# A change to a kernel

A Trainium2 kernel in raw Bass. Each change is traced through the code before it is run; then its result is given, and at the end why.

## The inputs

From the reference program:

~~~python
D_MODEL = 1024
BATCH = 1
SEQ = 512
DEPTH = 2
CTX_LEN = 256
GRID_W = 64
BLOCK = 128
WINDOW = 128
ROPE_BASE = 10000.0
EPS = 1e-6
N_MOD = 6
D_FF = 4 * D_MODEL
A_HEADS = 4
A_HEAD_DIM = D_MODEL // 8
A_WIDTH = A_HEADS * A_HEAD_DIM
A_GATES = 4 * A_HEADS
B_HEADS = 8
B_KV_HEADS = 2
B_HEAD_DIM = D_MODEL // 16
B_WIDTH = B_HEADS * B_HEAD_DIM
B_KV_WIDTH = B_KV_HEADS * B_HEAD_DIM
AB_IN = 4 * A_WIDTH + A_GATES + B_WIDTH + 2 * B_KV_WIDTH
AB_OUT = A_WIDTH + B_WIDTH
C_HEADS = 8
C_KV_HEADS = 2
C_HEAD_DIM = D_MODEL // 8
C_WIDTH = C_HEADS * C_HEAD_DIM
C_KV_WIDTH = C_KV_HEADS * C_HEAD_DIM
C_IN = C_WIDTH + 2 * C_KV_WIDTH
D_MIX = D_MODEL
HEAD_DIM = 64
A_WIDTH_2 = A_HEADS * HEAD_DIM
A_CHUNK = 128
B_DK = 64
B_DV = 64
B_WIDTH_2 = B_HEADS * B_DV
B_CONV = 4
B_CHUNK = 64
C_HEADS_2 = 4
C_DK = 32
C_DV = 64
C_KEY = C_HEADS_2 * C_DK
C_WIDTH_2 = C_HEADS_2 * C_DV
C_RANK = 16
C_TAU = 16.0
C_CHUNK = 64
D_FF_2 = 2816
ALPHA = (2.0 * DEPTH) ** 0.25
EPS_2 = 1e-5
def setup_inputs(seed=0):
    out = dict(first_inputs(seed))
    for name, value in second_inputs(seed + 1).items():
        if name != "x":
            out[name + "_2"] = value
    return out
def setup_inputs(seed=0):
    import zlib
    import numpy as np
    out = dict(_drawn_inputs(seed))
    spreads = {}
    factors = {'norm1_g': 3.129,
     'mlstm_norm_g': 8.0,
     'swa_q_norm_g': 8.0,
     'swa_k_norm_g': 8.0,
     'swa_sink': 8.0,
     'c_q_norm_g': 8.0,
     'c_k_norm_g': 8.0,
     'sgu_ln_g_2': 8.0,
     'sgu_ln_b_2': 57.543,
     'sgu_b_2': 3.502,
     'gdn_norm_g_2': 2.838,
     'gla_gate_b_2': 8.0,
     'gla_norm_g_2': 5.131}
    for name, (base, spread) in spreads.items():
        noise = np.random.default_rng([zlib.crc32(name.encode()), seed]).standard_normal(out[name].shape)
        drawn = base * np.exp(spread * noise) if base else spread * noise
        out[name] = __import__('jax').numpy.asarray(drawn.astype(out[name].dtype))
    for name, factor in factors.items():
        out[name] = (out[name] * factor).astype(out[name].dtype)
    return out
~~~

## The kernel

This version passes the check below. Parts that the changes do not touch are left out, as marked.

~~~python
from contextlib import ExitStack
import numpy as np
import concourse.bass as bass
from concourse import mybir
F32 = mybir.dt.float32
F32R = mybir.dt.float32r
ALU = mybir.AluOpType
ACT = mybir.ActivationFunctionType
AX = mybir.AxisListType.X
P = 128
D = 1024
KD = D // P
CTX = 256
SEQ = 512
TOK = CTX + SEQ
# ... lines 16 to 39 left out
SHARED = [("ident", 128), ("ones", 128), ("blk64", 128), ("neg_ge", 128), ("neg_le", 128)]
# ... lines 41 to 50 left out
SHARED_AT, N_SHARED = offsets(SHARED)
FIRST_AT, N_FIRST = offsets(FIRST)
SECOND_AT, N_SECOND = offsets(SECOND)
def consts():
# ... lines 55 to 57 left out
    a["ones"] = np.ones((P, P))
# ... lines 59 to 75 left out
    return [np.concatenate([np.asarray(a[n], np.float32) for n, _ in group], 1) for group in (SHARED, FIRST, SECOND)]
def rope_tables(head_dim):
# ... lines 78 to 82 left out
    reps = P // ang.shape[0]
# ... lines 84 to 106 left out
def stream():
# ... lines 108 to 119 left out
    for l in range(2):
        for f in ("f", None, "g"):
# ... lines 122 to 128 left out
            else:
                s += mlp_stream([f"{f}1_{l}", f"{f}3_{l}"], f"{f}2_{l}", FF2, PARTS[2], 2)
# ... lines 131 to 136 left out
        self.sem = sem
# ... lines 138 to 147 left out
        self.bank, self.ready, self.who, self.freed, self.reuse = bank, ready, who, freed, reuse
# ... lines 149 to 153 left out
        bank = self.first + self.n % (8 - self.first)
# ... lines 155 to 159 left out
def program(nc, xT_d, vec_d, shared_d, first_d, second_d, gup_d, sguw_d, sgub_d, crow_d, ada_d, w_d, out_d):
    with ExitStack() as ctx:
# ... lines 162 to 165 left out
        def with_rounded(name, shape):
            at = -(-nc.sbuf_base // 32) * 32
            return (ctx.enter_context(nc.sbuf_tensor(name, shape, F32)),
                    nc.alloc_sbuf_tensor_at(name + "_r", shape, F32R, offset=at))
        XH = ctx.enter_context(nc.sbuf_tensor("XH", [P, 2 * KD, TOK], F32))
        X, H = XH[:, 0:KD, :], XH[:, KD:2 * KD, :]
# ... lines 172 to 177 left out
        con = sb("con", N_SHARED)
# ... lines 179 to 183 left out
        PS = ctx.enter_context(nc.psum_tensor("PS", [P, 8, 512], F32))
        def V(name, i=0, n=1):
            return vec[:, VOFF[name][0] + i:VOFF[name][0] + i + n]
        def C(name, i=0, n=P):
            if name in SHARED_AT:
                return con[:, SHARED_AT[name] + i:SHARED_AT[name] + i + n]
            at = FIRST_AT[name] if name in FIRST_AT else SECOND_AT[name]
            return con2[:, at + i:at + i + n]
# ... lines 192 to 215 left out
        dve_step = signal("dve_step")
# ... lines 217 to 281 left out
        def first_mean_pe(pe):
            pe.wait_ge(part_sum.sem, part_sum.next("pe"))
            pe.matmul(PS[:, 1, :], C("ones"), scratch[:], start=True, stop=True).then_inc(first_mean.sem, 1)
        def row_sums_pe(pe, t):
            if t["sums"] == "mean":
# ... lines 287 to 289 left out
                pe.matmul(PS[:, 1, :], C("ones"), scratch[:], start=True, stop=False)
                pe.wait_ge(tile_acc.sem, tile_acc.next("pe", KD - 2))
                pe.matmul(PS[:, 0, :], C("ones"), sq_buf(t, 0, lo, hi), start=True, stop=False)
                pe.wait_ge(evac["dve"].sem, o.freed)
                pe.matmul(PS[:, 1, :], C("ones"), X[:, t["m"], lo:hi], start=False, stop=True).then_inc(sum_ready.sem, 1)
                pe.wait_ge(tile_sq.sem, tile_sq.next("pe", KD))
                pe.matmul(PS[:, 0, :], C("ones"), sq_buf(t, t["m"], lo, hi), start=False, stop=True).then_inc(sum_ready.sem, 1)
                return
            n = len(t["segs"])
            for i, (lo, hi) in enumerate(t["segs"]):
                pe.wait_ge(tile_acc.sem, tile_acc.at("pe", (KD - 3) * n + i))
                pe.matmul(PS[:, i, 0:hi - lo], C("ones"), sq_buf(t, 0, lo, hi), start=True, stop=False)
            for i, (lo, hi) in enumerate(t["segs"]):
                pe.wait_ge(tile_sq.sem, tile_sq.at("pe", (KD - 1) * n + i))
                pe.matmul(PS[:, i, 0:hi - lo], C("ones"), sq_buf(t, t["m"], lo, hi), start=False, stop=True).then_inc(sum_ready.sem, 1)
# ... lines 305 to 496 left out
        def ftile(rhs, segs, who, ev, kt=KD, post=None, late=None):
            return dict(mode="F", n=1, kt=kt, segs=segs, rhs=rhs, ev=ev, post=post, late=late, outs=[banks.take(who) for _ in segs],
                        last_slab=planned(kt))
        def ttile(rhs, toks, n, who, ev):
            return dict(mode="T", n=n, kt=KD, segs=[(P * t, P * t + P) for t in toks], rhs=rhs, ev=ev, post=None, late=None,
                        outs=[banks.take(who) for _ in toks], last_slab=planned(KD, n))
# ... lines 503 to 532 left out
        def copy_act(dst, scale=1.0):
            def ev(eng, ps, lo, hi):
                return nc.scalar.activation(dst(lo, hi), ps, ACT.Copy, scale=scale)
            return ev
        def copy_square(dst, sq):
            def ev(eng, ps, lo, hi):
                nc.scalar.activation(dst(lo, hi), ps, ACT.Copy)
# ... lines 540 to 542 left out
        def norm_beside(group, mat, scale, gain, rotate, turn):
            def pe_fn(pe):
                for j, (src, sq, o) in enumerate(group):
# ... lines 546 to 548 left out
                    pe.matmul(PS[:, j, 0:src.shape[-1]], C(mat), sq, start=True, stop=True).then_inc(bn_sum.sem, 1)
                    bn_sum.advance("pe", 1)
            def act_fn(act):
                for j, (src, sq, o) in enumerate(group):
                    act.wait_ge(bn_sum.sem, bn_sum.next("act"))
                    ins = nc.scalar.activation(sq, PS[:, j, 0:src.shape[-1]], ACT.Ln, bias=V("eps1"), scale=scale)
                a_link(act, ins)
                for src, sq, o in group:
                    nc.scalar.activation(sq, sq, ACT.Exp, scale=-0.5).then_inc(bn_std.sem, 1)
# ... lines 558 to 565 left out
        def func_act(dst, func):
            def ev(eng, ps, lo, hi):
                return nc.scalar.activation(dst(lo, hi), ps, func)
            return ev
        def copy_dve(dst):
            def ev(eng, ps, lo, hi):
                return nc.vector.tensor_copy(dst(lo, hi), ps)
            return ev
        def rows_dve_to(pieces, first):
            def ev(eng, ps, lo, hi):
                for dst, at, n in pieces:
                    ins = nc.vector.tensor_copy(dst[0:n, lo - first:hi - first], ps[at:at + n])
# ... lines 578 to 600 left out
        def inverse_roots(act, segs, eps, centred):
            def log(i):
# ... lines 603 to 605 left out
                return nc.scalar.activation(root(i)[:, 0:hi - lo], PS[:, i, 0:hi - lo], ACT.Ln, bias=V(eps), scale=1.0 / D)
            def power(i):
                r = root(i)[:, 0:segs[i][1] - segs[i][0]]
                nc.scalar.activation(r, r, ACT.Exp, scale=-0.5).then_inc(std_ready.sem, 1)
# ... lines 610 to 630 left out
        def first_sums_pe(pe, segs):
            for i, (lo, hi) in enumerate(segs):
                pe.wait_ge(first_acc.sem, first_acc.at("pe", (KD - 2) * len(segs) + i))
                pe.matmul(PS[:, i, 0:hi - lo], C("ones"), tmp_sq[:, 0, lo:hi], start=True, stop=True).then_inc(sum_ready.sem, 1)
# ... lines 635 to 689 left out
        def modulate(l, n):
            def affine(act, k, lo, hi):
                for s, a, b in streams(lo, hi):
                    ins = nc.scalar.activation(H[:, k, a:b], H[:, k, a:b], ACT.Identity,
                                               bias=mods[:, l, s, 24 * n + k:24 * n + k + 1], scale=amul[:, l, s, n, k:k + 1])
                return ins
            return affine
        def layer_norm_affine(name, l):
            def affine(act, k, lo, hi):
                return nc.scalar.activation(X[:, k, lo:hi], H[:, k, lo:hi], ACT.Identity, bias=V(name + "_b", 8 * l + k),
                                            scale=V(name + "_g", 8 * l + k))
# ... lines 701 to 704 left out
        def ada_act(act):
            act.dma_start(con[:], shared_d).then_inc(loaded.sem, 16)
# ... lines 707 to 745 left out
            ins.then_inc(ada_done.sem, 1)
        def ada_dve(dve):
            dve.wait_ge(vec_loaded.sem, 16)
            dve.wait_ge(loaded.sem, 32)
            sum_ready.advance("dve", len(ALL))
            first_squares_dve(dve, ALL)
            dve.wait_ge(std_ready.sem, std_ready.next("dve", len(ALL)))
            for k in range(KD):
                for i, (lo, hi) in enumerate(ALL):
                    nc.vector.tensor_tensor(H[:, k, lo:hi], X[:, k, lo:hi], root(i)[:, 0:hi - lo], ALU.mult).then_inc(norm_ready.sem, 1)
            dve.wait_ge(ada_done.sem, 1)
            for s in range(2):
                v_link(dve, nc.vector.tensor_tensor(mods[:, 0, s, 0:ADA_FIRST],
                                                    PS[:, 6, 0:2 * ADA_FIRST].rearrange("p (m s) -> p m s", s=2)[:, :, s],
                                                    V("ada_b", 0, ADA_FIRST), ALU.add))
                gain(0, s, 0)
        hn_sq, hn_sum = signal("head_squares_ready"), signal("head_sums_ready")
        hn_std, hn_done = signal("head_std_ready"), signal("head_normed")
        HSQ, HRS = 4, 8
        def head_norm(items, at):
            sq = [area(at + 512 * i, 512) for i in range(HSQ)]
            rs = [area(at + 512 * (HSQ + i), 512) for i in range(HRS)]
            per = -(-len(items) // -(-len(items) // HRS))
            def width(it):
                return it[0].shape[-1]
            def act_fn(act):
                for g in range(0, len(items), per):
                    group = range(g, min(g + per, len(items)))
                    for i in group:
                        if i >= HSQ:
                            act.wait_ge(hn_sum.sem, hn_sum.at("act", i - HSQ))
                        nc.scalar.activation(sq[i % HSQ][:, 0:width(items[i])], items[i][0], ACT.Square).then_inc(hn_sq.sem, 1)
                    for i in group:
                        act.wait_ge(hn_sum.sem, hn_sum.at("act", i))
                        if i >= HRS:
                            act.wait_ge(hn_done.sem, hn_done.at("act", i - HRS))
                        it = items[i]
                        ins = nc.scalar.activation(rs[i % HRS][:, 0:width(it)], PS[:, i % 8, 0:width(it)], ACT.Ln, bias=V(it[4]), scale=it[3])
                    a_link(act, ins)
                    for i in group:
                        r = rs[i % HRS][:, 0:width(items[i])]
                        nc.scalar.activation(r, r, ACT.Exp, scale=-0.5).then_inc(hn_std.sem, 1)
                hn_sum.advance("act", len(items))
                hn_done.advance("act", len(items))
            def pe_fn(pe):
                for i, it in enumerate(items):
                    pe.wait_ge(hn_sq.sem, hn_sq.at("pe", i))
                    if i >= 8:
                        pe.wait_ge(hn_std.sem, hn_std.at("pe", i - 8))
                    pe.matmul(PS[:, i % 8, 0:width(it)], C(it[2]), sq[i % HSQ][:, 0:width(it)], start=True, stop=True).then_inc(hn_sum.sem, 1)
                hn_sq.advance("pe", len(items))
                hn_std.advance("pe", len(items))
            def dve_fn(dve):
                for i, (src, dst, _, _, _, gain, extra) in enumerate(items):
                    r = rs[i % HRS][:, 0:src.shape[-1]]
                    dve.wait_ge(hn_std.sem, hn_std.at("dve", i))
                    ins = nc.vector.scalar_tensor_tensor(out=dst, in0=src, scalar=gain, in1=r, op0=ALU.mult, op1=ALU.mult)
                    if extra is not None:
                        v_link(dve, ins)
                        ins = nc.vector.tensor_tensor(dst, dst, extra, ALU.mult)
                    ins.then_inc(hn_done.sem, 1)
                hn_std.advance("dve", len(items))
            return pe_fn, act_fn, dve_fn
# ... lines 809 to 815 stand in the diff
            n = len(units)
            def nk(g):
                return CTX + (g["lat"][1] - g["lat"][0] if g["lat"] else 0)
            def s_all(i, g):
                return PS[:, 2 * (i % 2):2 * (i % 2) + 2, :].rearrange("p a b -> p (a b)")[:, 256:256 + nk(g)]
            def key_tiles(g):
                return list(range(NCT)) + (list(range(g["lat"][0] // P, g["lat"][1] // P)) if g["lat"] else [])
            def col(i, what):
                return small[:, 8 * what + i % 8:8 * what + i % 8 + 1]
            def diag(u):
                return diags[:, P * (u % 3):P * (u % 3) + P]
            def pe_fn(pe):
                for i in range(n + 3):
                    if i < n:
                        g, j = units[i]
                        if i >= 2:
                            pe.wait_ge(at_p.sem, at_p.at("pe", i - 2))
                        ins = pe.matmul(PS[:, 2 * (i % 2), 256:512], g["q"][j], g["k"][j][:, 0:CTX], start=True, stop=True)
                        if g["lat"]:
                            lo, hi = g["lat"]
                            ins = pe.matmul(PS[:, 2 * (i % 2) + 1, 0:hi - lo], g["q"][j], g["k"][j][:, lo:hi], start=True, stop=True)
                        ins.then_inc(at_s.sem, 1)
                    if i >= 6:
                        gi, quarter = (i - 6) // 4, (i - 6) % 4
                        g = groups[gi]
                        kts = key_tiles(g)
                        if quarter == 0:
                            pe.wait_ge(at_tc.sem, at_tc.at("pe", 4 * gi + 3))
                            if gi >= 2:
                                pe.wait_ge(at_oc.sem, at_oc.at("pe", gi - 2))
                        last = gi == len(groups) - 1
                        for t in range(0 if last else len(kts) * quarter // 4, len(kts) if last else len(kts) * (quarter + 1) // 4):
                            ins = pe.matmul(PS[0:g["m"], 6 + gi % 2, :], g["v"](kts[t]), turned[gi % 2][:, t, :],
                                            start=(t == 0), stop=(t == len(kts) - 1))
                        if last or quarter == 3:
                            ins.then_inc(at_o.sem, 1)
                    if 2 <= i < n + 2:
# ... lines 853 to 858 stand in the diff
                        for t in range(len(kts)):
                            turned_ps, p_tile = PS[:, 4 + t // 4, (t % 4) * P:(t % 4) * P + P], probs[u % 3][:, t * P:t * P + P]
                            if by_diagonal:
                                ins = pe.matmul(turned_ps, p_tile, diag(u), start=True, stop=True)
                            else:
                                ins = pe.transpose(turned_ps, p_tile, C("ident"))
                        ins.then_inc(at_t.sem, 1)
                for s_, c_ in ((at_p, n), (at_n, n), (at_tc, n), (at_oc, len(groups))):
                    s_.advance("pe", c_)
            def dve_fn(dve):
                for i in range(n + 1):
                    if i < n:
                        g, j = units[i]
                        dve.wait_ge(at_s.sem, at_s.at("dve", i))
                        for c_, mask in g["masks"]:
                            s_c = s_all(i, g)[:, c_:c_ + P]
                            ins = nc.vector.tensor_tensor(s_c, s_c, C(mask), ALU.add)
                        if g["masks"]:
                            v_link(dve, ins)
                        v_link(dve, nc.vector.tensor_reduce(col(i, 0), s_all(i, g), AX, ALU.max))
                        if g["sinks"]:
                            v_link(dve, nc.vector.tensor_scalar(col(i, 1), col(i, 0), scale, g["sinks"][j], ALU.mult, ALU.max))
                            ins = nc.vector.tensor_scalar(col(i, 2), col(i, 1), -1.0, None, ALU.mult)
                        else:
                            ins = nc.vector.tensor_scalar(col(i, 2), col(i, 0), -scale, None, ALU.mult)
                        ins.then_inc(at_nb.sem, 1)
                    if i >= 1:
                        u = i - 1
                        g, j = units[u]
                        dve.wait_ge(at_p.sem, at_p.at("dve", u))
                        if g["sinks"]:
                            v_link(dve, nc.vector.tensor_tensor(col(u, 3), col(u, 3), col(u, 4), ALU.add))
                        v_link(dve, nc.vector.reciprocal(col(u, 5), col(u, 3)))
                        if by_diagonal:
                            if u >= 3:
                                dve.wait_ge(at_t.sem, at_t.at("dve", u - 3))
                            nc.vector.tensor_scalar(diag(u), C("ident"), col(u, 5), None, ALU.mult).then_inc(at_n.sem, 1)
                        else:
                            nc.vector.tensor_scalar(probs[u % 3][:, 0:nk(g)], probs[u % 3][:, 0:nk(g)], col(u, 5), None,
                                                    ALU.mult).then_inc(at_n.sem, 1)
                at_s.advance("dve", n)
                at_p.advance("dve", n)
                at_t.advance("dve", n)
            def act_fn(act):
                for i in range(n + 4):
                    if i < n:
                        g, j = units[i]
                        act.wait_ge(at_nb.sem, at_nb.at("act", i))
                        if i >= 3:
                            act.wait_ge(at_t.sem, at_t.at("act", i - 3))
                        if g["sinks"]:
                            nc.scalar.activation(col(i, 4), g["sinks"][j], ACT.Exp, bias=col(i, 2))
                        nc.scalar.activation(probs[i % 3][:, 0:nk(g)], s_all(i, g), ACT.Exp, bias=col(i, 2), scale=scale,
                                             accum_out=col(i, 3)).then_inc(at_p.sem, 1)
                    if 2 <= i < n + 2:
                        u = i - 2
                        g, j = units[u]
                        gi = u // 4
                        act.wait_ge(at_t.sem, at_t.at("act", u))
                        if j == 0 and gi >= 2:
                            act.wait_ge(at_o.sem, at_o.at("act", gi - 2))
                        kt = len(key_tiles(g))
                        src = PS[:, 4:6, :].rearrange("p a b -> p (a b)")[:, 0:kt * P].rearrange("p (a b) -> p a b", a=kt)
                        nc.scalar.activation(turned[gi % 2][:, 0:kt, j * P:j * P + P], src, ACT.Copy).then_inc(at_tc.sem, 1)
                    if i == n + 3 or (i >= 10 and (i - 10) % 4 == 0):
                        gi = len(groups) - 1 if i == n + 3 else (i - 10) // 4
                        g = groups[gi]
                        act.wait_ge(at_o.sem, at_o.at("act", gi))
                        g["put"](PS[0:g["m"], 6 + gi % 2, :].rearrange("p (h q) -> p h q", h=4)).then_inc(at_oc.sem, 1)
                at_nb.advance("act", n)
                at_t.advance("act", n)
                at_o.advance("act", len(groups))
            return pe_fn, act_fn, dve_fn
        qa, ka, oa, qb = (area(3072 * i, 4, TOK) for i in range(4))
        kb, gi, gf = area(12288, TOK), area(13056, TOK), area(13824, TOK)
        va = area(14592, 6, 4 * 129).rearrange("p t (h c) -> p t h c", h=4)
        vb = area(17688, 6, P)
        def to(dst):
            return lambda lo, hi: dst[:, lo:hi]
        def values_act(eng, ps, lo, hi):
            return nc.scalar.activation(va[:, lo // P, 0:3, 0:P], ps.rearrange("p (h c) -> p h c", h=3), ACT.Copy)
        def last_values_dve(eng, ps, lo, hi):
            nc.vector.tensor_copy(va[:, lo // P, 3, 0:P], ps[:, 0:P])
            return nc.vector.tensor_copy(vb[:, lo // P, :], ps[:, P:2 * P])
        sqb, sqkb = area(6144, 4, TOK), area(14592, TOK)
        turn_b = area(15360, 512)
        def rotate_b(dve, t, tmp):
            sin = C("sin64", 0, 512)
            for q in range(4):
                to_, of_ = slice(32 * q, 32 * q + 32), slice(32 * (q ^ 1), 32 * (q ^ 1) + 32)
                ins = nc.vector.tensor_tensor(tmp[to_], t[of_], sin[of_], ALU.mult)
            v_link(dve, ins)
            v_link(dve, nc.vector.tensor_tensor(t, t, C("cos64", 0, 512), ALU.mult))
            nc.vector.tensor_tensor(t, t, tmp, ALU.add)
        def ab_plan():
            banks.first = 2
            t = [ftile(x_h, ALL, "dve", rows_dve_to([(gi, 0, 64), (gf, 64, 64)], 0))]
            t.append(ftile(x_h, ALL, "act", copy_square(to(kb), to(sqkb))))
            t += [ftile(x_h, ALL, "act", copy_square(to(qb[:, m, :]), to(sqb[:, m, :]))) for m in range(4)]
            t += [ftile(x_h, ALL, "act", copy_act(to(qa[:, m, :]))) for m in range(4)]
            t += [ftile(x_h, ALL, "act", copy_act(to(ka[:, m, :]), P ** -0.5)) for m in range(4)]
            t += [ftile(x_h, ALL, "act", func_act(to(oa[:, m, :]), ACT.Sigmoid)) for m in range(4)]
            t.append(ttile(x_h, range(NT), 3, "act", values_act))
            t.append(ttile(x_h, range(NT), 2, "dve", last_values_dve))
            banks.first = 0
            ada_over(t, range(0, 48), 3)
            t[-1]["ada_close"] = (0, 16, 40)
            def group(tile, x, sq, gain):
                return norm_beside([(x[:, a:b], sq[:, a:b], o) for (a, b), o in zip(ALL, tile["outs"])], "blk64", 1.0 / 64, gain,
                                   rotate_b, [(x[:, CTX:TOK], turn_b)])
            groups = [group(t[1], kb, sqkb, V("swa_k"))] + [group(t[2 + m], qb[:, m, :], sqb[:, m, :], V("swa_q")) for m in range(4)]
            for i, g in enumerate(groups):
                t[3 + i]["beside_pe"], t[4 + i]["beside_act"], t[4 + i]["beside_dve"] = g
            first_turn = t[4]["beside_dve"]
            def first_dve(dve):
                dve.wait_ge(first_loaded.sem, 16)
                first_turn(dve)
            t[4]["beside_dve"] = first_dve
            t[9]["beside_act"] = lambda act: gates_act(act, t[0]["outs"])
            t[10]["beside_dve"], t[11]["beside_dve"], t[12]["beside_dve"] = gates_sum_dve, gates_max_dve, gates_close_dve
            t[15]["beside_pe"] = gates_pe
            return together(t, 3)
        def residual(l, gate, m):
            def ev(eng, ps, lo, hi):
                for s, a, b in streams(lo, hi):
                    ins = nc.vector.scalar_tensor_tensor(out=X[:, m, a:b], in0=ps[:, a - lo:b - lo],
                                                         scalar=mods[:, l, s, gate + m:gate + m + 1],
                                                         in1=X[:, m, a:b], op0=ALU.mult, op1=ALU.add)
                return ins
            return ev
        def out_plan(l, segs):
            banks.first = 2
            tiles = with_sums([ftile(x_h, segs, "dve", residual(l, 16, m)) for m in range(KD)], "squares")
            banks.first = 0
            return together(tiles, 3 if len(segs) == 2 else 4)
# ... lines 994 to 1037 left out
        F_, g_ = gf[0:64, :], gi[0:64, :]
# ... lines 1039 to 1046 left out
        def gates_act(act, outs):
# ... lines 1048 to 1051 left out
            a_link(act, nc.scalar.activation(T1, T1, ACT.Exp, scale=-1.0))
            nc.scalar.activation(T1, T1, ACT.Ln, bias=V("one")[0:64]).then_inc(gate_act.sem, 1)
        def gates_copy_act(act):
            act.wait_ge(gt_ready.sem, 2)
            nc.scalar.activation(gt, PS[:, 0, 0:384].rearrange("p (t d h) -> p t d h", t=6, d=2)[:, :, :, 0:4], ACT.Copy)
            nc.scalar.activation(emt, PS[:, 1, 0:384].rearrange("p (t d h) -> p t d h", t=6, d=2)[:, :, :, 0:4], ACT.Exp,
                                 scale=-1.0).then_inc(gate_copied.sem, 1)
            act.wait_ge(gate_copied.sem, 1)
        def scan(dve, dst, src, other, op, start):
            v_link(dve, nc.vector.tensor_tensor_scan(dst[0:32, :], src[0:32, :], other[0:32, :], start, op, op))
            v_link(dve, nc.vector.tensor_tensor_scan(dst[32:64, 0:CTX][:, ::-1], src[32:64, 0:CTX][:, ::-1],
                                                     other[32:64, 0:CTX][:, ::-1], start, op, op))
            v_link(dve, nc.vector.tensor_tensor_scan(dst[32:64, CTX:TOK][:, ::-1], src[32:64, CTX:TOK][:, ::-1],
                                                     other[32:64, CTX:TOK][:, ::-1], dst[32:64, 0:1], op, op))
# ... lines 1066 to 1077 left out
        def gates_pe(pe):
            pe.wait_ge(bn_std.sem, bn_std.next("pe", 10))
            pe.wait_ge(gate_rows.sem, 1)
            for t in range(NT):
                ins = pe.transpose(PS[:, 0, 64 * t:64 * t + 64], gi[0:64, P * t:P * t + P], C("ident")[0:64, 0:64])
# ... lines 1083 to 1090 left out
        STEPS = [(i, s) for i, (_, (_, hi)) in enumerate(PASSES) for s in range(hi // P)]
        PASS_END = [max(n for n, (j, _) in enumerate(STEPS) if j == i) for i in range(len(PASSES))]
# ... lines 1093 to 1105 left out
        def mlstm_pe(pe):
# ... lines 1107 to 1124 left out
            for n, (i, s) in enumerate(STEPS):
# ... lines 1126 to 1133 left out
                for d in range(2):
                    a, b, _ = reach(d, s, lo, hi)
# ... lines 1136 to 1141 left out
        def mlstm_act(act):
# ... lines 1143 to 1147 left out
            for n, (i, s) in enumerate(STEPS):
# ... lines 1149 to 1153 left out
                for d in range(2):
                    a, b, q = reach(d, s, lo, hi)
                    bias = gt[:, s, d, h:h + 1]
                    if q is not None:
                        ins = nc.scalar.activation(W_[:, n % WSLOTS, d, q:q + P], diag_buf(d, s), ACT.Exp, bias=bias)
                        a, b = (q + P, b) if d == 0 else (a, q)
                    if b > a:
                        ins = nc.scalar.activation(W_[:, n % WSLOTS, d, a:b], PS[:, d, a:b], ACT.Exp, bias=bias, scale=-1.0)
                ins.then_inc(ml_e.sem, 1)
                if s == 1 and i >= 1:
                    squares(i - 1)
            squares(len(PASSES) - 1)
        def mlstm_dve(dve):
            def diagonals(i):
                dve.wait_ge(ml_g.sem, i + 1)
                lo, hi = PASSES[i][1]
                for s in range(lo // P, hi // P):
                    for d, mask in enumerate(("neg_ge", "neg_le")):
                        q = s * P - lo
                        ins = nc.vector.scalar_tensor_tensor(out=diag_buf(d, s), in0=PS[:, d, q:q + P], scalar=-1.0, in1=C(mask),
                                                             op0=ALU.mult, op1=ALU.add)
                ins.then_inc(ml_diag.sem, 1)
            def divide(i):
                h, (lo, hi) = PASSES[i]
                nt = (hi - lo) // P
                nb = nt // 2
                sums = PS[:, 4:8, :].rearrange("p (d b) (u c) -> p d b u c", d=2, u=2)
                floor = emt[:, lo // P:hi // P, :, h].rearrange("p (b u) d -> p d b u", u=2)
                r = row_div[:, 0:2 * nt].rearrange("p (d b u) -> p d b u", d=2, u=2)
                other = mean[:, 0:hi - lo].rearrange("p (b u c) -> p b u c", u=2, c=P)
                out = head_rows(h, lo, hi)
                dve.wait_ge(ml_p.sem, PASS_END[i] + 1)
                den = sums[:, :, 0:nb, :, P]
                v_link(dve, nc.vector.tensor_tensor(r, den, floor, ALU.max))
                v_link(dve, nc.vector.scalar_tensor_tensor(out=r, in0=den, scalar=-1.0, in1=r, op0=ALU.mult, op1=ALU.max))
                v_link(dve, nc.vector.reciprocal(row_div[:, 0:2 * nt], row_div[:, 0:2 * nt]))
                nc.vector.tensor_tensor(out, sums[:, 0, 0:nb, :, 0:P], r[:, 0].unsqueeze(3).to_broadcast([P, nb, 2, P]), ALU.mult)
                nc.vector.tensor_tensor(other, sums[:, 1, 0:nb, :, 0:P], r[:, 1].unsqueeze(3).to_broadcast([P, nb, 2, P]),
                                        ALU.mult).then_inc(ml_free.sem, 1)
                dve.wait_ge(ml_free.sem, i + 1)
                nc.vector.tensor_tensor(out, out, other, ALU.add).then_inc(ml_h.sem, 1)
            diagonals(0)
            for n, (i, s) in enumerate(STEPS):
                h, (lo, hi) = PASSES[i]
                dve.wait_ge(ml_e.sem, n + 1)
                dve.wait_ge(ml_s.sem, n + 1)
                if n == PASS_END[i] and i + 1 < len(PASSES):
                    diagonals(i + 1)
                for d in range(2):
                    a, b, _ = reach(d, s, lo, hi)
                    w = W_[:, n % WSLOTS, d, a:b]
                    ins = nc.vector.tensor_tensor(w, w, PS[:, 2 + n % 2, a:b], ALU.mult)
                ins.then_inc(ml_w.sem, 1)
                if s == 0 and i >= 1:
                    divide(i - 1)
            divide(len(PASSES) - 1)
        kd = area(3072, 2, TOK)
        dup_ready, dup_copied = signal("keys_doubled"), signal("doubled_keys_copied")
        def mlstm_out_act(act):
            rs = small[:, 136:160]
            a_link(act, nc.scalar.activation(rs, rs, ACT.Ln, bias=V("eps1"), scale=1.0 / P))
            nc.scalar.activation(rs, rs, ACT.Exp, scale=-0.5).then_inc(mo_std.sem, 1)
            act.wait_ge(dup_ready.sem, 1)
            for n in range(2):
                for j, (a, b) in enumerate(ALL):
# ... lines 1219 to 1224 stand in the diff
            ins.then_inc(dup_ready.sem, 1)
# ... lines 1226 to 1231 stand in the diff
                ins.then_inc(mo_t.sem, 1)
        def mlstm_out_dve(dve):
            def put(h):
                dve.wait_ge(mo_t.sem, h + 1)
                for j, (a, b) in enumerate(ALL):
                    nc.vector.scalar_tensor_tensor(out=H[:, h, a:b], in0=PS[:, 2 * h + j, 0:b - a], scalar=V("mlstm_g", h),
                                                   in1=oa[:, h, a:b], op0=ALU.mult, op1=ALU.mult)
            dve.wait_ge(mo_std.sem, 1)
            for h in range(4):
                rows = qa[:, h, :].rearrange("p (t c) -> p t c", c=P)
                nc.vector.tensor_tensor(rows, rows, row_sq[:, h, :].unsqueeze(2).to_broadcast([P, NT, P]), ALU.mult).then_inc(mo_ht.sem, 1)
                if h >= 1:
                    put(h - 1)
            put(3)
        def b_groups():
            out = []
            for blk in range(NT):
                if blk < NCT:
                    lat, masks = None, []
                else:
                    a, b = max(blk - 1, NCT), min(blk + 2, NT)
                    lat = (a * P, b * P)
                    masks = [(CTX + (t - a) * P, m) for t, m in ((blk - 1, "neg_ge"), (blk + 1, "neg_le")) if a <= t < b]
                for kv in range(2):
                    heads = [4 * kv + j for j in range(4)]
                    half = [64 * (h % 2) for h in heads]
                    def put(ps, kv=kv, blk=blk):
                        for par in range(2):
                            ins = nc.scalar.activation(H[64 * par:64 * par + 64, 4 + 2 * kv:6 + 2 * kv, blk * P:blk * P + P],
                                                       ps[:, par::2, :], ACT.Copy)
                        return ins
                    out.append(dict(q=[qb[o:o + 64, h // 2, blk * P:blk * P + P] for h, o in zip(heads, half)],
# ... lines 1264 to 1270 stand in the diff
        sqk, sqq = area(7168, 2, TOK), area(8704, 8, 512)
        turn_c = [area(12800 + 512 * i, 512) for i in range(2)]
        def rotate_c(dve, t, tmp):
            sin = C("sin128", 0, 512)
            nc.vector.tensor_tensor(tmp[0:64], t[64:128], sin[64:128], ALU.mult)
            v_link(dve, nc.vector.tensor_tensor(tmp[64:128], t[0:64], sin[0:64], ALU.mult))
            v_link(dve, nc.vector.tensor_tensor(t, t, C("cos128", 0, 512), ALU.mult))
            nc.vector.tensor_tensor(t, t, tmp, ALU.add)
        def c_plan():
            banks.first = 2
            t = [ftile(x_h, ALL, "act", copy_square(to(kc[:, m, :]), to(sqk[:, m, :]))) for m in range(2)]
            t += [ftile(x_h, LAT, "act", copy_square(to_lat(qc[:, m, :]), to_lat(sqq[:, m, :]))) for m in range(8)]
            t.append(ttile(x_h, range(NT), 2, "act", copy_act(lambda lo, hi: vc[:, lo // P, :])))
            banks.first = 0
            def k_group(m):
                return norm_beside([(kc[:, m, a:b], sqk[:, m, a:b], o) for (a, b), o in zip(ALL, t[m]["outs"])], "ones", 1.0 / P, V("c_k"),
                                   rotate_c, [(kc[:, m, CTX:TOK], turn_c[0])])
            def q_group(m):
                return norm_beside([(qc[:, i, :], sqq[:, i, :], t[2 + i]["outs"][0]) for i in (m, m + 1)], "ones", 1.0 / P, V("c_q"),
                                   rotate_c, [(qc[:, m + i, :], turn_c[i]) for i in range(2)])
            for at, g in ((4, k_group(0)), (5, k_group(1)), (6, q_group(0)), (7, q_group(2)), (8, q_group(4))):
                t[at]["beside_pe"], t[at + 1]["beside_act"], t[at + 1]["beside_dve"] = g
            last_pe, t[10]["beside_act"], t[10]["beside_dve"] = q_group(6)
            t[10]["beside_pe_at"] = {3: last_pe}
            first_turn = t[5]["beside_dve"]
            def first_dve(dve):
                dve.wait_ge(rope_loaded.sem, 16)
                first_turn(dve)
            t[5]["beside_dve"] = first_dve
            return together(t, 4)
        def to_lat(dst):
            return lambda lo, hi: dst[:, lo - CTX:hi - CTX]
        def c_groups():
            out = []
            for blk in range(NLT):
                for kv in range(2):
                    def put(ps, kv=kv, blk=blk):
                        return nc.scalar.activation(H[:, 4 * kv:4 * kv + 4, CTX + blk * P:CTX + blk * P + P], ps, ACT.Copy)
                    out.append(dict(q=[qc[:, 4 * kv + j, blk * P:blk * P + P] for j in range(4)], k=[kc[:, kv, :]] * 4,
                                    v=lambda kt, kv=kv: vc[:, kt, P * kv:P * kv + P], lat=(CTX, TOK), masks=[], sinks=None, put=put, m=P))
            return out
        attn_c = attention(c_groups(), P ** -0.5, 7168, 9472, False)
        up_, vp_ = area(0, 2, 512), area(1024, 2, 512)
        qkv = area(2048, 12, 512)
        zp = area(8192, 4, 512)
        de, be = area(10240, 512), area(10752, 512)
        qg, kg = area(11264, 512), area(11776, 512)
        rg = area(12288, 2, 512)
        gl = area(13312, 512)
        vg = area(13824, 4, 256)
        ktok, vtok = area(14848, 4, 512), area(16896, 4, 512)
        SC = 14848
        XL = X[:, :, CTX:TOK]
        Y = H[:, :, CTX:TOK]
        def ffn_plans(l):
            n = FF2 // P // PARTS[2]
            h_hi, h, h_lo = area(0, n, SEQ, of=arena_r), area(n * SEQ, n, SEQ), area(n * SEQ, n, SEQ, of=arena_r)
            out = []
            banks.first = 2
            for q in range(PARTS[2]):
                up = []
                for m in range(n):
                    a = ftile(x_x, LAT, "act", lambda eng, ps, lo, hi, m=m: nc.scalar.activation(h[:, m, :], ps, ACT.Silu))
# ... lines 1334 to 1363 left out
        def conv_first_tap(l, i):
            t = CONV_ORDER[i]
            def ev(act, ps, lo, hi):
# ... lines 1367 to 1369 left out
                return nc.scalar.activation(area(SC + 2048 + 512 * (i % 4), 512), ps, ACT.Copy, scale=V("conv", 48 * l + 36 + t))
# ... lines 1371 to 1390 left out
        def l2_roots_act(act):
# ... lines 1392 to 1395 left out
            for i in range(4):
                nc.scalar.activation(sq_l2[i], sq_l2[i], ACT.Exp, scale=-0.5).then_inc(l2_std.sem, 1)
# ... lines 1398 to 1447 left out
        def gla_gate_act(act, l):
# ... lines 1449 to 1451 left out
            a_link(act, nc.scalar.activation(gate_log, gate_log, ACT.Exp, scale=-1.0))
# ... lines 1453 to 1458 left out
        def gate_logs_act(act, l, gates):
# ... lines 1460 to 1464 left out
            a_link(act, nc.scalar.activation(row0, row0, ACT.Exp, scale=-1.0))
# ... lines 1466 to 1488 left out
        def zero_rows_dve(dve, l):
# ... lines 1490 to 1492 left out
            for _, t_r, at in row_splits:
# ... lines 1494 to 1504 left out
        def spread(pe, dst, name, at, rows, base=0):
            at += SECOND_AT[name]
            return pe.matmul(dst, con2_r[base:base + 40, at:at + P], rows[base:base + 40, :], start=True, stop=True)
# ... lines 1508 to 1565 left out
        _, e1, e2, kdec = (area(4096 + 512 * i, 512) for i in range(4))
# ... lines 1567 to 1577 left out
        def units_pe(pe, l):
            for t in range(2):
                ins = pe.matmul(PS[:, 0, :], C("ones"), vp_[:, t, :], start=(t == 0), stop=(t == 1))
            ins.then_inc(sg_z.sem, 1)
            pe.wait_ge(sg_sq.sem, sg_sq.next("pe"))
            for t in range(2):
                ins = pe.matmul(PS[:, 1, :], C("ones"), sq2[:, t, :], start=(t == 0), stop=(t == 1))
# ... lines 1585 to 1629 left out
        def units_act(act, l):
# ... lines 1631 to 1635 left out
            a_link(act, nc.scalar.activation(rstd[:], PS[:, 1, :], ACT.Ln, bias=V("eps2"), scale=1.0 / 256))
            nc.scalar.activation(rstd[:], rstd[:], ACT.Exp, scale=-0.5).then_inc(sg_std.sem, 1)
# ... lines 1638 to 1640 left out
            nc.scalar.activation(e2, bc, ACT.Exp, scale=-1.0)
# ... lines 1642 to 1821 left out
        def turned(q):
            return T32[quad(q), :, :].rearrange("p (k a) t -> p k a t", a=2)
        def solve_act(act):
# ... lines 1825 to 1832 left out
            for q in range(2):
                nc.scalar.activation(diagonal(q), turned(q), ACT.Copy)
            for g in range(2):
                act.wait_ge(so_off.sem, so_off.next("act"))
                nc.scalar.activation(X64[quad(1), 16 * g:16 * g + 16, 0:32], PS[quad(1), 4 + g, :].rearrange("p (m c) -> p m c", m=16),
                                     ACT.Copy, scale=-1.0).then_inc(so_offa.sem, 1)
# ... lines 1839 to 1881 left out
        def solve_dve(dve, l):
# ... lines 1883 to 1903 left out
            for q in (2, 3):
                nc.vector.tensor_copy(diagonal(q), turned(q))
# ... lines 1906 to 1916 left out
        S = area(11264, 4, P)
# ... lines 1918 to 2025 left out
        def mix_act(act):
# ... lines 2027 to 2029 left out
            for group in (range(4), range(4, 6)):
                for i in group:
                    act.wait_ge(mx_sum.sem, mx_sum.next("act"))
                    ins = nc.scalar.activation(sq_mix[i], PS[:, i % 4, :], ACT.Ln, bias=V("eps2"), scale=1.0 / 64)
                a_link(act, ins)
                for i in group:
                    nc.scalar.activation(sq_mix[i], sq_mix[i], ACT.Exp, scale=-0.5).then_inc(mx_std.sem, 1)
# ... lines 2037 to 2065 left out
        def add_gemm(tiles, before=None):
# ... lines 2067 to 2087 left out
        add_gemm(ab_plan(), before=silu_rows_act)
        add(mlstm_pe, lambda e: (gates_copy_act(e), mlstm_act(e)), mlstm_dve)
        add(mlstm_out_pe, mlstm_out_act, mlstm_out_dve)
        add(*attn_b)
# ... lines 2092 to 2096 left out
        add_gemm(c_plan(), before=rope_act)
# ... lines 2098 to 2118 left out
        def _(pe):
            for pe_part, _, _, barrier in stages:
# ... lines 2121 to 2125 left out
        def _(act):
            for _, act_part, _, barrier in stages:
# ... lines 2128 to 2132 left out
        def _(dve):
            for _, _, dve_part, barrier in stages:
# ... lines 2135 to 2139 left out
        def _(pool):
            ada_fetch(pool)
        @block.sync
        def _(sp):
# ... lines 2144 to 2154 left out
            sp.wait_ge(stage.sem, 3 * sum(barrier for _, _, _, barrier in stages))
            sp.wait_ge(stored.sem, 16 * KD)
def kernel(**inputs):
# ... lines 2158 to 2162 left out
    def rows(v, at):
        out = np.zeros((P, v.shape[0]), np.float32)
# ... lines 2165 to 2168 left out
    packed = dict(
# ... lines 2170 to 2178 left out
        eps1=np.full((P, 1), EPS1), eps2=np.full((P, 1), EPS2), epsl=np.full((P, 1), EPSL), one=np.ones((P, 1)))
    vec = np.concatenate([np.asarray(packed[n], np.float32) for n, _ in VECS], 1)
    assert vec.shape == (P, NVEC)
    def spread(w, pieces):
        out = np.zeros((w.shape[0], P), w.dtype)
# ... lines 2184 to 2205 left out
    ins, args = {}, []
    for name, arr in arrays.items():
        arr = np.ascontiguousarray(arr)
        ins[name + "_dram"] = arr
        args.append(nc.dram_tensor(name + "_dram", arr.shape, F32, kind="ExternalInput").ap())
# ... lines 2211 to 2214 left out
~~~

## The check

Each version is built for the chip and then run in the instruction-level simulator with its race detector on. The run must end, and the outputs must be finite and agree with the reference within bounds. A version can fail by a data race, a semaphore race, a deadlock, NaN or inf, wrong values, a read of memory that it has not written, or a refusal by the build. The simulator fills memory that was never written with NaN and refuses most reads of bytes that still belong to an earlier tile. The race detector takes semaphore waits and drains, with what follows from them, as order. Queue order serves between TensorE's matmuls and transposes, except in the row-tile case below; on another engine it does not order a compute instruction's write after an earlier compute instruction's read, whatever the distance. It also counts as data races, when nothing orders them, two engines on one PSUM bank and 32-partition quadrant, reads included; two matmuls from different row tiles of one tiling mode into one bank and quadrant; and two Pool instructions in which different Q7 cores both read or both write the same 16 partitions, the cores being counted from each operand's start partition. A wait on an engine's compute instruction covers its earlier compute instructions. Most reads of SBUF or PSUM bytes last written under another tensor's name are refused, padding included.

## Change 1, to the kernel above

~~~diff
--- before.py
+++ after.py
@@ -809,7 +809,10 @@
         at_s, at_nb, at_p = signal("scores_ready"), signal("minus_max_ready"), signal("exp_ready")
         at_n, at_t, at_tc = signal("probs_normed"), signal("probs_turned"), signal("turned_probs_copied")
         at_o, at_oc = signal("head_outputs_ready"), signal("head_outputs_copied")
-        def attention(groups, scale, p_at, pt_at, by_diagonal):
+        def keep_busy(pe, n, dst):
+            for _ in range(n):
+                pe.matmul(dst, C("ones"), con[:, 0:dst.shape[-1]], start=True, stop=True)
+        def attention(groups, scale, p_at, pt_at, by_diagonal, filled=0):
             units = [(g, j) for g in groups for j in range(4)]
             probs = [area(p_at + 768 * i, 768) for i in range(3)]
             turned = [area(pt_at + 3072 * i, 6, 512) for i in range(2)]
@@ -853,6 +856,8 @@
                         u = i - 2
                         g, j = units[u]
                         kts = key_tiles(g)
+                        if i < filled:
+                            keep_busy(pe, 1, PS[:, 2 * (i % 2), 0:256])
                         pe.wait_ge(at_n.sem, at_n.at("pe", u))
                         if u >= 1:
                             pe.wait_ge(at_tc.sem, at_tc.at("pe", u - 1))
@@ -1219,6 +1224,7 @@
                     ins = nc.scalar.activation(kd[:, n, a:b], PS[:, 4 + 2 * n + j, 0:b - a], ACT.Copy)
             ins.then_inc(dup_copied.sem, 1)
         def mlstm_out_pe(pe):
+            keep_busy(pe, 8, PS[:, 0, 384:512])
             for n in range(2):
                 for j, (a, b) in enumerate(ALL):
                     ins = pe.matmul(PS[:, 4 + 2 * n + j, 0:b - a], C(f"dup{n}"), kb[:, a:b], start=True, stop=True)
@@ -1226,6 +1232,7 @@
             for h in range(4):
                 if h == 2:
                     pe.wait_ge(dup_copied.sem, 1)
+                keep_busy(pe, 6, PS[:, 2 * h, 384:512])
                 pe.wait_ge(mo_ht.sem, h + 1)
                 for t in range(NT):
                     ins = pe.transpose(PS[:, 2 * h + t // 3, P * (t % 3):P * (t % 3) + P], qa[:, h, P * t:P * t + P], C("ident"))
@@ -1264,7 +1271,7 @@
                                     k=[kd[o:o + 64, kv, :] for o in half], v=lambda kt, kv=kv: vb[:, kt, 64 * kv:64 * kv + 64],
                                     lat=lat, masks=masks, sinks=[V("sink", h) for h in heads], put=put, m=64))
             return out
-        attn_b = attention(b_groups(), 64 ** -0.5, 0, 18464, False)
+        attn_b = attention(b_groups(), 64 ** -0.5, 0, 18464, False, filled=20)
         qc = area(0, 8, 512)
         kc = area(4096, 2, TOK)
         vc = area(5632, 6, 256)
~~~

### Trace

1. The hunks, in order.
 - Hunk one adds `keep_busy(pe, n, dst)`: n matmuls of `C("ones")` against `con[:, 0:width]` into `dst`, with no semaphore. It also adds a `filled=0` argument.
 - Hunk two, in attention's `pe_fn`: for `i < filled`, one matmul into `PS[:, 2 * (i % 2), 0:256]` before the `at_n` wait.
 - Hunk three: eight matmuls into `PS[:, 0, 384:512]` at the head of `mlstm_out_pe`.
 - Hunk four: six into `PS[:, 2 * h, 384:512]` before each `mo_ht` wait.
 - Hunk five: `attn_b` gets `filled=20`; `attn_c` keeps 0.

2. Operands of `keep_busy`. `C("ones")` is a [128,128] slice of `con`, and `con[:, 0:128]` or `con[:, 0:256]` is ident or ident plus ones, all F32 from `act.dma_start(con[:], shared_d)`. DVE waits for that load in `ada_dve`, and `C("ones")` already feeds earlier matmuls. Output is 128 or 256 fp32 columns, inside one 2 KiB bank. The function is defined before both callers. Nothing is refused here, and nothing unwritten is read.

3. Hunk three, bank 0. Could ACT or DVE still be reading bank 0 from `mlstm_act` or `diagonals`? The old first instruction of this stage already writes bank 4, which `divide(len(PASSES) - 1)` reads through `PS[:, 4:8, :]`. That divide follows the DVE wait on the last `ml_e`, and the last `ml_e` follows ACT's last reads of `PS[:, d, a:b]`. The barrier flags and the end of `mlstm_pe` are left out. Whatever orders bank 4 after the divide also orders bank 0 after those exps, so the suspicion closes.

4. Hunk four, by h.
 - h=0 fills bank 0 columns 384:512; the transposes then take 0:384 of banks 0 and 1.
 - h=1 fills bank 2 while DVE may run `put(0)` on banks 0 and 1: different banks.
 - h=2 fills bank 4, where ACT read the dup results; the fill stands after `pe.wait_ge(dup_copied.sem, 1)`, so those copies are over.
 - h=3 fills bank 6, also after that wait, while `put(2)` may read banks 4 and 5.

 The fill's start flag clears has_written bits in its bank, but each later transpose overwrites and none accumulates. This hunk holds.

5. Hunk two, counts. `b_groups` gives 6 blocks × 2 = 12 groups, so n=48 units. The guard `2 <= i < n + 2` with `i < 20` runs the fill for i=2..19. The bank is 0 for even i and 2 for odd i. `s_all(i, g)` starts at column 256 of bank 2*(i%2), so the columns do not overlap. Does the bank?

6. Trip i=2 on TensorE. It waits `at_p.at("pe", 0)`, then writes unit 2's scores with `pe.matmul(PS[:, 2 * (i % 2), 256:512], ...)`, bank 0. Group 0 has `lat` None, so `ins.then_inc(at_s.sem, 1)` rides on that matmul. `i >= 6` is false. The fill then writes `PS[:, 0, 0:256]`, bank 0, all four quadrants. The next wait, `at_n`, comes after it.

7. DVE at i=2: `dve.wait_ge(at_s.sem, at_s.at("dve", i))`, then `tensor_reduce(col(i, 0), s_all(i, g), AX, ALU.max)` reads bank 0 columns 256:512. The increment that releases it is on the score matmul, one instruction before the fill. Does anything order fill against reduce? DVE waits for nothing later from TensorE, and TensorE's earlier waits cover only unit 0's `at_p`. The wait that would cover unit 2's readers, `at_p.at("pe", 2)`, comes only at i=4. So nothing orders them. The Trainium skill's PSUM page says TensorE writing while VectorE reads one bank and quadrant collides even at disjoint columns.

8. Middle trip i=10: scores go to bank 0 (and bank 1 if the group has lat), `at_s` is raised, possibly an output quarter into bank 6 or 7, then the fill into bank 0. DVE's masks and reduce on unit 10, and ACT's `ACT.Exp` over `s_all(10, g)` after `at_nb`, are equally free against it. Last trip i=19 repeats this on bank 2. From i=20 the fills stop.

9. Values: columns 0:256 of banks 0 and 2 are never read by this stage, and the score matmuls are single start/stop groups, so finite numbers would be unaffected. The fills wait on nothing new, so no cycle arises.

10. Weighing: the `mlstm_out_pe` fills hold on the printed lines. The attention fill shares a bank with the scores just announced, unordered against DVE's reduce on each of 18 trips, the first at i=2. The forecast is a PSUM bank conflict reported as a data race.

Verdict before the run: it fails with a data race (chance of passing: 4 in 100).

### Result

The version failed with a data race.

~~~text
PsumBankConflict: PSUM bank conflict (core 0): DVE READ(PS) and the earlier PE WRITE(PS) both use PSUM bank 0, partitions 0-31, and nothing orders them: the earlier instruction is PE instruction #1504 and engine DVE is only synchronized with PE instructions through #1503.
Prior Instruction I-1767 :  PE Matmult out=[dt.float32@PS_set:[[4096, 128], [1, 256]]] in=[dt.float32@con_set:[[640, 128], [1, 256]], dt.float32@con_set+128:[[640, 128], [1, 128]]] start_tensor_calc=True stop_tensor_calc=True tile_size=(128, 128) tile_position=(0, 0) 
Current Instruction I-23524 : DVE TensorReduce wait:S[scores_ready]>=3 out=[dt.float32@small_set+2:[[160, 128], [1, 1]]] in=[dt.float32@PS_set+256:[[4096, 128], [1, 256]]] op=AluOpType.max axis=AxisListType.X  update:S[dve_step]++1
~~~

## Trying a fix

Step 7 found this fault: PE Matmult I-1767 (#1504) is the i=2 fill in bank 0, and the TensorReduce I-23524 awaits `scores_ready`>=3, which covers PE only through #1503. The fill needs a bank whose readers are finished; bank 4 is free after the `at_tc` wait.

~~~diff
--- before.py
+++ after.py
@@ -857,9 +857,9 @@
                         g, j = units[u]
                         kts = key_tiles(g)
-                        if i < filled:
-                            keep_busy(pe, 1, PS[:, 2 * (i % 2), 0:256])
-                        pe.wait_ge(at_n.sem, at_n.at("pe", u))
                         if u >= 1:
                             pe.wait_ge(at_tc.sem, at_tc.at("pe", u - 1))
+                        if i < filled:
+                            keep_busy(pe, 1, PS[:, 4, 0:256])
+                        pe.wait_ge(at_n.sem, at_n.at("pe", u))
                         for t in range(len(kts)):
                             turned_ps, p_tile = PS[:, 4 + t // 4, (t % 4) * P:(t % 4) * P + P], probs[u % 3][:, t * P:t * P + P]
~~~

ACT's copy of unit u-1 ends before each fill, and its copy of unit u waits for `at_t`, raised after it. At u=0 the `at_p` wait reaches back through ACT and `at_nb` to DVE's earlier `put` reads of bank 4. The transposes overwrite the columns that are read. Swapping the waits adds no cycle: both already preceded the transposes. The remaining risk is a fault hidden in left-out lines, which looks small. Chance of passing: 93 in 100.

The patched version passed the check.

The pass confirms that the conflict is gone and nothing else is reported; the patched version was not run on a chip. The patch cures the fault and keeps all 18 fills of `attn_b`. It gives up part of their reach: for `u >= 1` a fill now follows the `at_tc` wait and can cover only the `at_n` wait. The fills in `mlstm_out_pe` passed with it, not alone.

## Why change 1 failed

The check's rule goes by PSUM bank and 32-partition quadrant, so disjoint columns do not part TensorE's write from DVE's read. Before the change the score matmul that raises `at_s` was TensorE's last write to its bank until the `at_p` wait two trips later, which follows the readers.

A chip would be harmed whenever the two accesses overlap: the Trainium skill's PSUM page measured TensorE writes against VectorE reads as `PSUM_COLLISION`, disjoint columns included, with mostly wrong data read (this kernel not run on a chip).

The trace in hindsight. The forecast was right. Step 7 decided it, naming the pair and trip that the message reports.

Step 7 is false in one side remark: the readers of unit 2 are covered before `at_p.at("pe", 2)` at i=4. At i=3 TensorE waits for `at_n.at("pe", 1)`, which DVE raises after its reduce of unit 2, and for `at_tc.at("pe", 0)`, which ACT raises after its `ACT.Exp` of unit 2. Both waits still come after the fill of i=2, so the verdict does not change.

Step 8 is false in "DVE's masks and reduce on unit 10": unit 10 is in group 2, block 1, below NCT = 2, so its `masks` list is empty. Masks begin with unit 16.

Step 9's "finite numbers would be unaffected" can fail on a chip, since the PSUM page says colliding readers mostly get wrong data. For the simulator it is not run.

Step 3 rested on an ordering in left-out lines, which it inferred from the old version's write to bank 4. The patched version leaves the fills of banks 0, 2, 4 and 6 in `mlstm_out_pe` as they were, so its pass settles that doubt, for the checker only.

To carry over. When a filler matmul is added after a matmul that has already signalled its reader, check whether it shares that reader's PSUM bank and quadrant; disjoint columns do not separate them, and the earlier increment does not cover the later write. If it does share them, move the filler to a bank whose readers are finished, or let a wait place it after the read.
